# A change to a kernel

A Trainium2 kernel in raw Bass. Each change is traced through the code before it is run; then its result is given, and at the end why.

## The inputs

From the reference program:

~~~python
D_MODEL = 1024
BATCH = 1
SEQ = 512
DEPTH = 1
HEAD_DIM = 64
ATTN_WIDTH = D_MODEL // 2
N_ATTN_HEADS = ATTN_WIDTH // HEAD_DIM
N_KV_HEADS = 2
KV_WIDTH = N_KV_HEADS * HEAD_DIM
WINDOW = 128
BLOCK = 128
ROPE_THETA = 500000.0
ROTARY_DIM = HEAD_DIM // 4
POOL_WINDOWS = (2, 4, 8, 16)
N_POOL_GROUPS = len(POOL_WINDOWS)
POOL_WIDTH = D_MODEL // 2
POOL_GROUP_WIDTH = POOL_WIDTH // N_POOL_GROUPS
MIX_WIDTH = ATTN_WIDTH + POOL_WIDTH
IN_WIDTH = ATTN_WIDTH + 2 * KV_WIDTH + POOL_WIDTH
D_FF = 2816
EPS = 1e-6
DEPTH_2 = 2
CHUNK = 64
ROPE_THETA_2 = 10000.0
A_Q_HEADS = (D_MODEL // 2) // HEAD_DIM
A_KV_HEADS = A_Q_HEADS // 4
A_WINDOW = 128
A_PREV_CHUNKS = A_WINDOW // CHUNK
B_KEY_DIM = 128
B_VAL_DIM = 128
B_HEADS = (D_MODEL // 2) // B_VAL_DIM
B_BLOCK = 32
C_HEADS = D_MODEL // HEAD_DIM
C_PREV_CHUNKS = 8
REL_CLIP = 128
CONV_WIDTH = 3
A_Q_DIM = A_Q_HEADS * HEAD_DIM
A_KV_DIM = A_KV_HEADS * HEAD_DIM
B_QK_DIM = B_HEADS * B_KEY_DIM
B_V_DIM = B_HEADS * B_VAL_DIM
def setup_inputs(seed=0):
    out = dict(first_inputs(seed))
    for name, value in second_inputs(seed + 1).items():
        if name != "x":
            out[name + "_2"] = value
    return out
def setup_inputs(seed=0):
    import zlib
    import numpy as np
    out = dict(_drawn_inputs(seed))
    spreads = {}
    factors = {'sink_logits': 64.0, 'even_sinks_2': 64.0, 'hgrn_norm_w_2': 7.749, 'ffn_conv_b_2': 3.335}
    for name, (base, spread) in spreads.items():
        noise = np.random.default_rng([zlib.crc32(name.encode()), seed]).standard_normal(out[name].shape)
        drawn = base * np.exp(spread * noise) if base else spread * noise
        out[name] = jnp.asarray(drawn.astype(out[name].dtype))
    for name, factor in factors.items():
        out[name] = (out[name] * factor).astype(out[name].dtype)
    return out
~~~

## The kernel

This version passes the check below. Parts that the changes do not touch are left out, as marked.

~~~python
import concourse.bass as bass
import numpy as np
from concourse import mybir
from contextlib import ExitStack
F32 = mybir.dt.float32
F32R = mybir.dt.float32r
U32 = mybir.dt.uint32
ALU = mybir.AluOpType
ACT = mybir.ActivationFunctionType
P = 128
T = 512
D = 1024
KD = D // P
# ... lines 14 to 19 left out
PAIR = 2 * KD * P
# ... lines 21 to 24 left out
PAD = 8
# ... lines 26 to 31 left out
COL = {}
_c = 0
for _name, _n in _VECS:
    COL[_name] = _c
    _c += _n
NVEC = _c
class Stage:
    def __init__(self, name, kind, pairs, groups, evac, first=0):
        self.name, self.kind, self.pairs, self.groups, self.evac = name, kind, pairs, groups, evac
        self.first = first
# ... lines 42 to 47 left out
STAGES = [
# ... lines 49 to 57 left out
PAIR_TILES = []
for _s in STAGES:
    _s.q0, _s.g0, _s.p0 = _q, _g, _p
# ... lines 61 to 65 left out
BY = {s.name: s for s in STAGES}
for _n, _x, _r in (("up1", 0, 0), ("in1", 1, 1), ("up2", 2, 2), ("in2", 3, 4), ("up3", 4, 6), ("in3", 5, 8), ("up4", 6, 10)):
    BY[_n].x_index, BY[_n].stat = _x, _r
for _n, _x, _r, _v, _f in (("down1", 1, 1, "mix_norm", 0.5), ("out1", 2, 2, "ffn2_norm", 1.0), ("down2", None, 3, None, 0.5),
                           ("out2", None, 5, None, 1.0), ("down3", None, 7, None, 1.0), ("out3", None, 9, None, 1.0),
                           ("down4", None, 11, None, 1.0)):
    BY[_n].x_index, BY[_n].stat, BY[_n].next_norm, BY[_n].factor = _x, _r, (COL[_v] if _v else None), _f
NW = COL["norm_w_2"]
BARRIERS = {
    "down2": dict(kind="final", col=COL["final_norm"], next_col=NW + 0 * KD, x_index=3, stat=4, h0=0),
    "out2": dict(kind="post", col=NW + 1 * KD, next_col=NW + 2 * KD, x_index=4, stat=6, h0=8),
    "down3": dict(kind="post", col=NW + 3 * KD, next_col=NW + 4 * KD, x_index=5, stat=8, h0=16),
    "out3": dict(kind="post", col=NW + 5 * KD, next_col=NW + 6 * KD, x_index=6, stat=10, h0=24),
# ... lines 79 to 87 stand in the diff
    dict(heads=8, grouped=True, back=1, ahead=0, q=16, k=20, v=21),
]
for _i, _a in enumerate(ATTENTIONS):
# ... lines 91 to 96 left out
def wait(eng, sem, count):
    if not isinstance(count, int) or count > 0:
        eng.wait_ge(sem, count)
def chunk(t, m, width=T):
    if isinstance(m, int):
        return t[:, m * width:(m + 1) * width]
    return t[:, bass.ds(m * width, width)]
def column(t, c):
    return t[:, c:c + 1] if isinstance(c, int) else t[:, bass.ds(c, 1)]
def repeat(eng, n, body, first=0, last=0):
    first = min(first, n)
# ... lines 108 to 118 left out
def build(nc, x_t, vecs, weights, mixer_consts, pool_tab, small_consts, pool_w, sinks, rel_bias, out_t, scratch, skew, stop=None):
# ... lines 120 to 122 left out
    with ExitStack() as ctx:
        base = nc.sbuf_base
        place = [(base + 31) // 32 * 32]
        ROOM = T * 4
# ... lines 127 to 132 left out
        def sem(name):
            return ctx.enter_context(nc.semaphore(name))
        act_at = place[0]
# ... lines 136 to 139 left out
        raw = new("raw", 2 * PAIR)
        w_hi = new("w_hi", 2 * PAIR, F32R)
        w_lo = new("w_lo", 2 * PAIR, F32R)
        gate = new("gate", T)
# ... lines 144 to 150 left out
        vec = new("vec", NVEC)
# ... lines 152 to 156 left out
        ident, mean_d, mean_head = small[:, 0:P], small[:, P:2 * P], small[:, 2 * P:3 * P]
        proj = at("proj", [P, 24 * T], F32, act_at)
        mconst = at("mconst", [P, 4 * T], F32, act_at + 24 * ROOM)
        mix_hi = act[:, 28 * T:36 * T]
        mix_lo = act[:, 36 * T:44 * T]
# ... lines 162 to 168 left out
        xs = lambda n, words, k: at(n, [P, words], F32, x_at + k * ROOM)
# ... lines 170 to 173 left out
        near = [xs(f"near{k}", T, k) for k in range(6, 12)]
        score = near[:2] + [spare[2]]
# ... lines 176 to 188 stand in the diff
        s_t = up_at("s_t", 2 * T, 20)
        osq = up_at("osq", T, 22)
        reset = up_at("reset", T, 23)
        ring = up_at("ring", 9 * T, 0)
        weigh = up_at("weigh", 4 * T, 9)
        turned = up_at("turned", 4 * T, 13)
        v_turned = up_at("v_turned", 2 * T, 17)
        biases = up_at("biases", 4 * T, 19)
        mask3 = up_at("mask3", P, 23)
        ps = ctx.enter_context(nc.psum_tensor("ps", [P, 8 * T], F32))
        bank = lambda b, n=1: ps[:, b * T:(b + n) * T]
        STATS_BANK, WARM_BANK = 4, 7
        SCORE_BANK, TURN_BANK = 4, 6
        raw_landed = [sem(f"raw_landed{k}") for k in range(2)]
# ... lines 203 to 208 stand in the diff
        gate_ready = sem("gate_ready")
        gated_ready = sem("gated_ready")
        prod_ready = sem("prod_ready")
# ... lines 212 to 227 left out
        mix_hi_ready = sem("mix_hi_ready")
        mix_ready = sem("mix_ready")
# ... lines 230 to 232 left out
        const_landed = sem("const_landed")
# ... lines 234 to 250 left out
        pool_diff = sem("pool_diff")
        pool_ps = sem("pool_ps")
# ... lines 253 to 266 left out
        g_rope_read = sem("g_rope_read")
        g_rope_done = sem("g_rope_done")
        g_swapped = sem("g_swapped")
# ... lines 270 to 402 left out
        def attention_dve(eng, a, link):
# ... lines 404 to 407 left out
            def rotated(out, plain, turned, done, count):
                link(eng.tensor_tensor(rot_a[:, :], plain, cos, ALU.mult))
                link(eng.tensor_tensor(rot_b[:, :], turned, sin, ALU.mult))
                eng.tensor_tensor(out, rot_a[:, :], rot_b[:, :], ALU.add).then_inc(done, 1)
# ... lines 412 to 419 left out
            for step in range(len(units) + LAG_MIX + 1):
# ... lines 421 to 428 left out
                if step < len(units):
                    c, hh, n, lo, nk = units[step]
                    k = stat_col(c, hh, n)
                    eng.wait_ge(scores_ps, u0 + step + 1)
                    if step >= 3:
                        eng.wait_ge(probs, u0 + step - 2)
# ... lines 435 to 440 left out
                c, e = divmod(step - 7 - LAG_MIX, 8)
                if e == 0 and 0 <= c < nc_:
                    eng.wait_ge(mix_hi_ready, KD * a + c + 1)
                    eng.tensor_tensor(chunk(mix_lo, c), bank(5 + c % 2), chunk(mix_hi, c).bitcast(F32), ALU.subtract)\
                        .then_inc(mix_ready, 1)
                c, e = divmod(step - AHEAD[a], 8)
                if e == 0 and 0 <= c < nc_ - 1:
                    rotate(c + 1)
# ... lines 449 to 455 stand in the diff
                eng.tensor_tensor(pool_e[:, :], csum[:, PAD + half:PAD + half + T + 1], csum[:, PAD - half:PAD - half + T + 1],
                                  ALU.subtract).then_inc(csum_used, 1)
# ... lines 458 to 460 left out
                eng.tensor_tensor(gated[:, :], pool_e[:, 0:T], pool_e[:, 1:T + 1], ALU.add).then_inc(pool_step, 1)
                eng.wait_ge(pool_step, 2 * g + 2)
                eng.tensor_tensor(own, gated[:, :], own, ALU.subtract).then_inc(pool_diff, 1)
        def skewed(hd):
            return skew[hd, 0:5 * P * P].rearrange("(p w) -> p w", w=5 * P)[:, P - 1:P - 1 + T]
        def bias_gpsimd(eng):
            for hd in range(16):
                own = chunk(biases, hd % 4)
                if hd == 0:
                    eng.wait_ge(table_landed, 64)
                    eng.wait_ge(const_landed, 48)
                if hd >= 4:
                    eng.wait_ge(w_max, 8 * (hd // 2 - 1))
                eng.dma_start(own, skewed(hd)).then_inc(bias_landed[hd % 2], 16)
                eng.wait_ge(bias_landed[hd % 2], 16 * (hd // 2 + 1))
                eng.tensor_scalar(own, own, 8.0, None, ALU.mult).then_inc(bias_scaled, 1)
                eng.wait_ge(bias_scaled, hd + 1)
                eng.tensor_tensor(own[:, 3 * P:T], own[:, 3 * P:T], mask3[:, :], ALU.add).then_inc(bias_ready, 1)
        IN3, OUT3 = BY["in3"], BY["out3"]
# ... lines 480 to 485 left out
        def wait_tile(eng, st, i):
            ends = st.tile_ends()
            if ends[i] % (2 * KD) == 0:
                eng.wait_ge(pair_done, st.q0 + ends[i] // (2 * KD))
            else:
                eng.wait_ge(part_done, st.p0 + sum(e % (2 * KD) > 0 for e in ends[:i + 1]))
        STEPS = KD * NB
        def keys(c, n):
            return (3 * c + 1) % 9 * T, (n + 1) * P
        def pair_bank(c):
            return bank(1 + c % 2 * 2)
# ... lines 497 to 500 left out
        def row_col(u, hh=0, n=1):
# ... lines 502 to 568 left out
        def slot_dve(eng, i, link):
# ... lines 570 to 590 left out
            if n == 0 and 0 <= c < KD:
                eng.wait_ge(w_mix_hi, c + 1)
                eng.tensor_tensor(chunk(mix_lo, c), pair_bank(c), chunk(mix_hi, c).bitcast(F32), ALU.subtract).then_inc(w_mix, 1)
# ... lines 594 to 599 left out
        def grouped_pe(pe, a, i):
# ... lines 601 to 611 left out
            if 0 <= i < GSTEPS:
                c, n, lo, hi = steps[i]
                if n == 0:
                    pe.wait_ge(g_rope_done, c + 2)
                    pe.wait_ge(g_swapped, 32)
                if i >= 1:
# ... lines 618 to 624 stand in the diff
            u = i - 3
            if 0 <= u < GSTEPS:
                c, n, lo, hi = steps[u]
                pe.wait_ge(g_copied, u + 1)
# ... lines 629 to 635 stand in the diff
                        ins = pe.matmul(pair_bank(c)[64 * hh:64 * hh + 64, n * P:(n + 1) * P], g_vtok[:, vc:vc + 64],
                                        g_turned_at(u)[:, hh, j * P:(j + 1) * P], start=j == 0, stop=j == hi - lo)
                ins.then_inc(g_weighed, 1)
        def grouped_act(eng, a, i):
            steps = GROUPED[a]
            u = i - 2
            if 0 <= u < GSTEPS:
# ... lines 643 to 648 left out
                eng.activation(g_turned_at(u)[:, :, 0:w], both[:, :, 0:w], ACT.Copy).then_inc(g_copied, 1)
            c, n = divmod(i - 7, NB)
            if n == 0 and 0 <= c < 4:
                eng.wait_ge(g_weighed, NB * (c + 1))
                eng.activation(chunk(mix_hi, c), pair_bank(c), ACT.Copy).then_inc(mix_hi_ready, 1)
# ... lines 654 to 660 left out
        def grouped_dve(eng, a, i, link):
# ... lines 662 to 672 left out
            if 0 <= i < GSTEPS:
# ... lines 674 to 676 left out
                for hh in range(2):
                    s = 8 * a + 2 * c + hh
                    eng.tensor_copy(exps_at(i, hh)[:, w:w + 1], neg_sink[:, s:s + 1])
                    eng.tensor_tensor_reduce(out=exps_at(i, hh)[:, 0:w], in0=bank(SCORE_BANK + hh)[:, 0:w],
                                             in1=key_bias(n, lo, hi - lo + 1), scale=-0.125, scalar=neg_sink[:, s:s + 1],
# ... lines 682 to 688 stand in the diff
            pe.matmul(bank(2 * ((st.g0 + j) % 2)), perm, chunk(proj, j), start=True, stop=True).then_inc(g_rope_ps, 1)
        def rope_dve(eng, st, j, r, link):
            eng.tensor_tensor(up[:, :], chunk(proj, j), cos, ALU.mult)
            eng.wait_ge(g_rope_ps, r + 1)
# ... lines 693 to 707 stand in the diff
        def hgrn_transpose(pe, src):
            for hd in range(4):
                for n in range(NB):
                    ins = pe.transpose(bank(4 + hd)[:, n * P:(n + 1) * P], src[:, hd * T + n * P:hd * T + (n + 1) * P], ident)
                ins.then_inc(hg_tp, 1)
        def hgrn_pe(pe):
            pe.wait_ge(mix_ready, KD + 4)
# ... lines 715 to 786 left out
        def hgrn_act(eng):
            def split(hd):
                eng.wait_ge(hg_norm, hd + 1)
                eng.activation(chunk(mix_hi, 4 + hd), up[:, :], ACT.Copy).then_inc(mix_hi_ready, 1)
# ... lines 791 to 845 left out
        def hgrn_dve(eng, link):
# ... lines 847 to 871 left out
            for hd in range(4):
# ... lines 873 to 875 left out
                for b in range(NHB - 1):
                    grp, r = divmod(b, 4)
                    add = bank(1 + r)[:, grp * P:(grp + 1) * P]
# ... lines 879 to 900 left out
        def _(sp):
            sp.dma_start(vec[:, :], vecs).then_inc(vec_landed, 16)
            sp.dma_start(small[:, :], small_consts).then_inc(vec_landed, 16)
            for st in stages:
                src = weights[st.name]
                def load(i, s, st=st, src=src):
                    per = 2 if st.kind == "in" else 4
# ... lines 908 to 940 left out
        def _(pe):
# ... lines 942 to 961 left out
            def stream_pe(pe, st):
                own = {2: TURN_BANK, 3: TURN_BANK + 1}
# ... lines 964 to 983 left out
            def split_pe(pe, st):
                for g in range(1, KD * KD + 1):
                    i, k, end = split_block(st, g)
                    q, t = st.q0 + (g - 1) // (2 * KD), (g - 1) % (2 * KD)
                    if t == 0:
                        pe.wait_ge(lo_rounded, q + 1)
                    if k in (0, st.first):
                        pe.wait_ge(evacuated, st.g0 + i - 1)
# ... lines 992 to 995 left out
                    if t == 2 * KD - 1:
                        last.then_inc(pair_done, 1)
# ... lines 998 to 1001 left out
            def in1_pe(pe, st):
                for g in range(1, KD * st.groups + 1):
                    j, k = divmod(g - 1, KD)
                    q = st.q0 + j // 2
                    if k == 0 and j % 2 == 0:
                        pe.wait_ge(lo_rounded, q + 1)
                    if k == 0:
                        pe.wait_ge(evacuated, st.g0 + j - 1)
                        if j - 2 in ROPED:
                            pe.wait_ge(g_rope_read, ROPED.index(j - 2) + 1)
# ... lines 1012 to 1014 left out
                    last = product(2 * ((st.g0 + j) % 2), tile_of(w_hi, q % 2, t), tile_of(w_lo, q % 2, t),
                                   chunk(x_split, k), chunk(x_split, KD + k), k == 0, k == KD - 1)
                    if k == KD - 1:
                        last.then_inc(pair_done if j % 2 else part_done, 1)
                    if g == 6:
# ... lines 1020 to 1034 stand in the diff
                for g in range(1, KD * KD + 1):
                    i, k, end = split_block(st, g)
                    q, t = st.q0 + (g - 1) // (2 * KD), (g - 1) % (2 * KD)
                    if t == 0:
                        pe.wait_ge(lo_rounded, q + 1)
                    if k in (0, st.first):
# ... lines 1041 to 1057 stand in the diff
                    hgrn_pe(pe)
                if st.name == "in1":
                    in1_pe(pe, st)
                    continue
                if st.name == "out1":
# ... lines 1063 to 1069 left out
                elif st.kind == "in":
# ... lines 1071 to 1074 left out
                    def body(i, u=2, st=st, r_hi=r_hi, r_lo=r_lo, ready=ready, mixed=mixed, stats_at=stats_at):
                        for s in range(u):
                            slot, pair_bank = (st.q0 + s) % 2, (st.g0 + s) % 2
                            wait(pe, lo_rounded, st.q0 + s + 1 + 2 * i)
                            wait(pe, evacuated, st.g0 + s - 1 + 2 * i)
                            for k in range(KD):
                                if s == 0:
                                    wait(pe, ready[0], ready[1] + k + 1)
# ... lines 1083 to 1091 left out
                            last.then_inc(pair_done, 1)
# ... lines 1093 to 1106 left out
                else:
                    a0 = KF * ("down1", "down2", "down3", "down4").index(st.name)
                    def body(i, st=st, a0=a0):
                        for mm in range(2):
                            b = 2 * ((st.g0 + mm) % 2)
                            wait(pe, evacuated, st.g0 + mm - 1 + 2 * i)
                            f = 0
                            for half in range(2):
                                s = 2 * mm + half
                                slot = (st.q0 + s) % 2
                                wait(pe, lo_rounded, st.q0 + s + 1 + 4 * i)
                                if mm == 0:
                                    wait(pe, act_ready, a0 + sum(HALF_TILES[:half + 1]))
# ... lines 1120 to 1123 left out
                                last.then_inc(pair_done, 1)
# ... lines 1125 to 1132 left out
        def round_weights(eng, q, i, per):
            slot = q % 2
            wait(eng, raw_landed[slot], 16 * (q // 2 + 1) + 8 * per * i)
            wait(eng, pair_done, q - 1 + per * i)
# ... lines 1137 to 1145 stand in the diff
        def square(eng, r, m, src, parity):
            wait_act(eng, ssum_ready, KD * r + m - 1)
            eng.activation(chunk(sq, parity), src, ACT.Square).then_inc(sq_ready, 1)
        def add_square(eng, r, m, parity):
            wait(eng, sq_ready, KD * r + m + 1)
            wait(eng, ssum_ready, KD * r + m)
            eng.tensor_tensor(ssum[:, :], ssum[:, :], chunk(sq, parity), ALU.add).then_inc(ssum_ready, 1)
        def square_apart(eng, r, m):
            eng.activation(chunk(squares, m), chunk(h, m), ACT.Square).then_inc(sq_ready, 1)
        def sum_squares(eng, r, link):
# ... lines 1156 to 1160 left out
            eng.tensor_tensor(ssum[:, :], squares[:, 0:T], squares[:, T:2 * T], ALU.add).then_inc(ssum_ready, KD)
        def round_x(eng, n, m, col):
            eng.activation(chunk(x_split, m), chunk(h, m), ACT.Copy, scale=column(vec, col + m)).then_inc(x_hi_ready, 1)
        def rest_x(eng, n, m, col):
            wait(eng, x_hi_ready, KD * n + m + 1)
            eng.scalar_tensor_tensor(chunk(x_split, KD + m), chunk(h, m), column(vec, col + m),
                                     chunk(x_split, m).bitcast(F32), ALU.mult, ALU.subtract).then_inc(x_ready, 1)
        @block.scalar
        def _(eng):
            def root(r):
                wait(eng, ms_ready, r + 1)
# ... lines 1172 to 1181 left out
            round_weights(eng, 1, 0, 0)
            for st in stages:
                if st.name == "out2":
                    attention_act(eng, 1)
                    hgrn_act(eng)
                if st.name == "in1":
# ... lines 1188 to 1214 stand in the diff
                            eng.wait_ge(evacuated, st.g0 + i + 1)
                            round_x(eng, st.x_index, m, st.next_norm)
                            square(eng, st.stat, m, chunk(h, m), m % 2)
                    continue
                if st.name == "in3":
# ... lines 1220 to 1227 stand in the diff
                if st.name == "out3":
# ... lines 1229 to 1236 stand in the diff
                            square(eng, st.stat, i - KD, chunk(y, i - KD), i % 2)
                if st.kind == "in" and st.evac in ("silu", "conv", "project"):
                    round_weights(eng, st.q0 + 2, 0, 0)
                    root(st.stat)
                f0 = KF * ("up1", "up2", "up3", "up4").index(st.name) if st.name.startswith("up") else 0
                def next_weights(i, s, per, st=st):
                    if isinstance(i, int) and st.q0 + s + per * i + 2 >= last_pair:
# ... lines 1244 to 1252 left out
                def pair_step(i, s, per, st=st, f0=f0):
                    f = s + 2 * i
                    if st.evac in ("silu", "conv"):
                        next_weights(i, s, per)
                        wait(eng, gate_ready, f0 + 1 + f)
                        eng.activation(gated[:, :], gate[:, :], ACT.Silu if st.evac == "silu" else ACT.Gelu)\
                            .then_inc(gated_ready, 1)
                    if st.evac in ("add", "hold"):
# ... lines 1261 to 1264 left out
                        for k, m in enumerate(ms):
                            if k == 0:
                                wait_act(eng, evacuated, g + 1)
# ... lines 1268 to 1273 left out
                    if st.evac in ("silu", "conv"):
                        wait_act(eng, prod_ready, f0 + 1 + f)
                        eng.activation(chunk(act, f), prod[:, :], ACT.Copy).then_inc(prod_hi, 1)
# ... lines 1277 to 1303 left out
        def _(eng):
            steps = [0]
            def link(ins):
                steps[0] += 1
                ins.then_inc(dve_step, 1)
                eng.wait_ge(dve_step, steps[0])
            def inverse(r):
                wait(eng, std_ready, r + 1)
# ... lines 1312 to 1315 left out
                wait(eng, spread, r + 1)
# ... lines 1317 to 1323 left out
            for st in stages:
# ... lines 1325 to 1327 left out
                if st.name == "in1":
# ... lines 1329 to 1331 left out
                    eng.wait_ge(pair_done, st.q0)
                    link(eng.memset(csum[:, 0:PAD + 1], 0.0))
                    for g in range(1, KD * st.groups + 1):
# ... lines 1335 to 1337 left out
                            eng.wait_ge(rstd_ready, 2)
                        grouped_dve(eng, 0, slot_of_in1(g), link)
                        if g % KD == 0:
# ... lines 1341 to 1356 stand in the diff
                    for g in range(1, KD * KD + 1):
                        grouped_dve(eng, 0, slot_of_in1(KD * IN1.groups + g), link)
                        i, _, end = split_block(st, g)
                        m = i % KD
                        if end:
                            wait_tile(eng, st, i)
                            if i >= KD:
                                eng.wait_ge(evacuated, st.g0 + m + 1)
                            eng.scalar_tensor_tensor(chunk(h, m), bank(2 * ((st.g0 + i) % 2)), st.factor, chunk(h, m), ALU.mult, ALU.add)\
                                .then_inc(evacuated, 1)
                            if i >= KD:
# ... lines 1368 to 1380 stand in the diff
                    for g in range(1, KD * st.groups + 1):
                        if g % SLOT == 0:
# ... lines 1383 to 1386 left out
                            eng.wait_ge(rstd_ready, 6)
                        for j in (0, 1, 2) if g == 3 * KD else (g // KD - 1,) if g % KD == 0 and g > 3 * KD else ():
# ... lines 1389 to 1396 stand in the diff
                    for g in range(1, KD * KD + 1):
                        if g % SLOT == 0 and g <= st.first * KD:
                            slot_dve(eng, KD * IN3.groups // SLOT + g // SLOT - 1 - SLOTS_BEFORE, link)
                        i, _, end = split_block(st, g)
                        m = i % KD
                        if end:
                            wait_tile(eng, st, i)
                            b = 2 * ((st.g0 + i) % 2)
                            if i < KD:
                                eng.tensor_copy(chunk(y, m), bank(b)).then_inc(evacuated, 1)
                            else:
                                eng.wait_ge(evacuated, st.g0 + m + 1)
# ... lines 1409 to 1416 stand in the diff
                    inverse(st.stat)
                    eng.tensor_copy(rstd[:, :], bank(STATS_BANK)).then_inc(rstd_ready, 1)
                    eng.wait_ge(rstd_ready, ("up1", "in1", "up2", "in2", "up3", "in3", "up4").index(st.name) + 1)
                if st.evac in ("add", "hold"):
                    link(eng.memset(ssum[:, :], 0.0))
                f0 = KF * ("up1", "up2", "up3", "up4").index(st.name) if st.name.startswith("up") else 0
# ... lines 1423 to 1435 left out
                def pair_step(i, s, per, st=st, f0=f0, conv0=conv0, layer=layer):
# ... lines 1437 to 1439 left out
                    if st.evac in ("silu", "conv"):
                        wait(eng, pair_done, done)
                        if st.evac == "silu":
                            eng.tensor_tensor(gate[:, :], bank(b), rstd[:, :], ALU.mult).then_inc(gate_ready, 1)
                            eng.tensor_tensor(up[:, :], bank(b + 1), rstd[:, :], ALU.mult).then_inc(evacuated, 1)
                        else:
                            eng.tensor_tensor(shifted[:, 2:], bank(b), rstd[:, :], ALU.mult).then_inc(u_ready, 1)
                            eng.tensor_tensor(up[:, :], bank(b + 1), rstd[:, :], ALU.mult).then_inc(evacuated, 1)
# ... lines 1448 to 1450 left out
                            wait(eng, u_ready, conv0 + 1 + f)
                            eng.tensor_scalar(prod[:, :], shifted[:, 2:], tap[2], cb, ALU.mult, ALU.add)\
                                .then_inc(conv_a, 1)
                            wait(eng, conv_a, conv0 + 1 + f)
                            eng.scalar_tensor_tensor(gate[:, :], shifted[:, 1:T + 1], tap[1], prod[:, :], ALU.mult, ALU.add)\
                                .then_inc(conv_b, 1)
                            wait(eng, conv_b, conv0 + 1 + f)
# ... lines 1458 to 1525 left out
        def _(eng):
# ... lines 1527 to 1536 left out
            for st in stages:
                if st.name == "in3":
                    eng.wait_ge(pair_done, st.q0)
                    eng.dma_start(mask3[:, :], mixer_consts[2][:, 2 * T:2 * T + P]).then_inc(const_landed, 16)
                    bias_gpsimd(eng)
                if st.name in IN:
                    eng.wait_ge(pair_done, st.q0)
                    a = IN.index(st.name)
                    eng.dma_start(mconst[:, :], mixer_consts[a]).then_inc(const_landed, 16)
                    if a == 0:
                        eng.dma_start(ptab[:, :], pool_tab).then_inc(tab_landed, 16)
                        eng.dma_start(pw[:, :], pool_w).then_inc(tab_landed, 16)
                if st.name == "out1":
                    pool_gpsimd(eng)
                if st.name in BARRIERS and BARRIERS[st.name]["kind"] == "post":
                    bar = BARRIERS[st.name]
                    for m in range(KD):
                        wait(eng, scaled_ready, bar["h0"] - 8 + m + 1)
                        eng.tensor_tensor(chunk(h, m), chunk(h, m), (gate, gated)[m % 2][:, :], ALU.add).then_inc(h_ready, 1)
            if stop is not None:
                eng.wait_ge(evacuated, stages[-1].g0 + stages[-1].groups)
# ... lines 1558 to 1561 left out
def lay_out(inputs):
    a = {k: np.asarray(v) for k, v in inputs.items()}
    feat = lambda v: v.reshape(-1, P).T
    x_t = a["x"][0].T.reshape(KD, P, T).transpose(1, 0, 2).reshape(P, KD * T)
    vecs = np.concatenate([feat(a[n].reshape(-1)) for n, _ in _VECS], axis=1)
    def tiles(w):
        k, m = w.shape
# ... lines 1569 to 1575 stand in the diff
    def twin(g, u):
        return pairs(np.stack([tiles(g), tiles(u)], axis=1).reshape(2 * KF, P, D))
    w = {}
# ... lines 1579 to 1585 stand in the diff
    w["out2"] = pairs(tiles(a["even_w_out_2"][0]))
# ... lines 1587 to 1593 stand in the diff
    arrays["pool_w"] = a["pool_w"][0].transpose(1, 0, 2).reshape(P, 4 * P)
    arrays["sinks"] = np.concatenate([a["sink_logits"][0], a["even_sinks_2"][0]]).reshape(1, 16)
    arrays["rel_bias"] = a["odd_rel_bias_2"][0][:, ::-1]
# ... lines 1597 to 1660 left out
~~~

## The check

Each version is built for the chip and then run in the instruction-level simulator with its race detector on. The run must end, and the outputs must be finite and agree with the reference within bounds. A version can fail by a data race, a semaphore race, a deadlock, NaN or inf, wrong values, a read of memory that it has not written, or a refusal by the build. The simulator fills memory that was never written with NaN and refuses most reads of bytes that still belong to an earlier tile. The race detector takes semaphore waits and drains, with what follows from them, as order. Queue order serves between TensorE's matmuls and transposes, except in the row-tile case below; on another engine it does not order a compute instruction's write after an earlier compute instruction's read, whatever the distance. It also counts as data races, when nothing orders them, two engines on one PSUM bank and 32-partition quadrant, reads included; two matmuls from different row tiles of one tiling mode into one bank and quadrant; and two Pool instructions in which different Q7 cores both read or both write the same 16 partitions, the cores being counted from each operand's start partition. A wait on an engine's compute instruction covers its earlier compute instructions. Most reads of SBUF or PSUM bytes last written under another tensor's name are refused, padding included.

## Change 1, to the kernel above

~~~diff
--- before.py
+++ after.py
@@ -79,9 +79,18 @@
     "down4": dict(kind="post", col=NW + 7 * KD, next_col=None, x_index=None, stat=None, h0=32),
 }
 IN2_ORDER = [*range(10, 14), *range(6, 10), *range(18, 22), *range(14, 18), *range(0, 6)]
-IN1_ORDER = [4, 0, 5, 1, 2, 3, 6, 7, 8, 9]
+IN1_ORDER = [6, 7, 8, 9, 4, 0, 1, 5, 2, 3]
 IN3_ORDER = [t for c in range(KD) for t in (c, KD + c, 2 * KD + c)]
 SLOT = 6
+WOVEN = (("in1", "out1"), ("in3", "out3"))
+def pieces_at(first, second, step):
+    if step < 2 * KD or step >= 2 * KD * (first.pairs + second.pairs) or step % 4:
+        return None
+    return first.q0 + step // (2 * KD) + 1, step % (2 * KD) // 4
+PIECED = [p[0] for a, b in WOVEN for g in range(2 * KD * (BY[a].pairs + BY[b].pairs))
+          for p in [pieces_at(BY[a], BY[b], g)] if p and p[1] == 0]
+def whole_rounds(q):
+    return q + 1 - sum(p <= q for p in PIECED)
 SLOTS_BEFORE = 4
 ATTENTIONS = [
     dict(heads=8, grouped=True, back=1, ahead=1, q=0, k=4, v=5),
@@ -176,13 +185,13 @@
         prob = near[2:] + [spare[3]]
         prob_t = xs("prob_t", 2 * T, 12)
         up_at = lambda n, words, k: at(n, [P, words], F32, act_at + k * ROOM)
-        pool_at = act_at + 15 * ROOM
+        pool_at = act_at + 14 * ROOM
         pw = at("pw", [P, 4 * P], F32, pool_at)
         ptab = at("ptab", [P, 4 * TAIL], F32, pool_at + ROOM)
         csum = at("csum", [P, T + 1 + 2 * PAD], F32, pool_at + 6 * ROOM)
         pool_e = at("pool_e", [P, T + 1], F32, pool_at + 8 * ROOM)
-        g_vtok, g_swap, g_exps = up_at("g_vtok", T, 10), up_at("g_swap", T, 11), up_at("g_exps", 4 * T, 32)
-        g_turned = [up_at("g_turned0", 2 * T, 12), up_at("g_turned1", 2 * T, 42)]
+        g_vtok, g_swap, g_exps = up_at("g_vtok", T, 10), up_at("g_swap", T, 11), up_at("g_exps", 4 * T, 16)
+        g_turned = [up_at("g_turned0", 2 * T, 12), up_at("g_turned1", 2 * T, 20)]
         hf, hq, hg, hv = (proj[:, k * T:(k + 4) * T] for k in (0, 4, 8, 12))
         he, hk, hc = up_at("he", 4 * T, 28), up_at("hk", 4 * T, 32), up_at("hc", 4 * T, 40)
         state = [xs("state0", 4 * T, 8), xs("state1", 4 * T, 12)]
@@ -203,6 +212,7 @@
         x_landed = [sem(f"x_landed{k}") for k in range(X_LOADS)]
         vec_landed = sem("vec_landed")
         hi_rounded = sem("hi_rounded")
+        hi_piece = sem("hi_piece")
         lo_rounded = sem("lo_rounded")
         pair_done = sem("pair_done")
         evacuated = sem("evacuated")
@@ -449,7 +459,7 @@
         def pool_gpsimd(eng):
             for g, w in enumerate(POOL_WINDOWS):
                 half = w // 2
-                own = chunk(proj, 6 + g)
+                own = chunk(proj, g)
                 eng.wait_ge(csum_done, g + 1)
                 eng.wait_ge(tab_landed, 32)
                 wait(eng, pool_diff, g)
@@ -618,7 +628,7 @@
                     pe.wait_ge(g_max, 2 * i)
                 for hh in range(2):
                     rows = slice(64 * hh, 64 * hh + 64)
-                    keys = chunk(proj, 0) if hh == c // 2 else g_swap
+                    keys = chunk(proj, ROPED[0]) if hh == c // 2 else g_swap
                     ins = pe.matmul(bank(SCORE_BANK + hh)[:, 0:(hi - lo + 1) * P], chunk(proj, q[c])[rows, n * P:(n + 1) * P],
                                     keys[rows, lo * P:(hi + 1) * P], start=True, stop=True)
                 ins.then_inc(g_scores, 1)
@@ -629,7 +639,7 @@
                 if n == 0:
                     pe.wait_ge(g_v_done, 1)
                     if c >= 2:
-                        pe.wait_ge(mix_ready, c - 1)
+                        pe.wait_ge(mix_ready, 4 + c - 1)
                 for j in range(hi - lo + 1):
                     vc = (lo + j) * P + 64 * (c // 2)
                     for hh in range(2):
@@ -682,7 +692,7 @@
                                              op0=ALU.add, op1=ALU.min, accum_out=NEG[:, row_col(i, hh)]).then_inc(g_max, 1)
             c, n = divmod(i - 7, NB)
             if n == 0 and 0 <= c < 4:
-                eng.wait_ge(mix_hi_ready, c + 1)
+                eng.wait_ge(mix_hi_ready, 4 + c + 1)
                 eng.tensor_tensor(chunk(mix_lo, c), pair_bank(c), chunk(mix_hi, c).bitcast(F32), ALU.subtract).then_inc(mix_ready, 1)
         def rope_pe(pe, st, j):
             pe.wait_ge(evacuated, st.g0 + j + 1)
@@ -693,15 +703,16 @@
             eng.tensor_tensor(prod[:, :], bank(2 * ((st.g0 + j) % 2)), sin, ALU.mult).then_inc(g_rope_read, 1)
             eng.wait_ge(g_rope_read, r + 1)
             eng.tensor_tensor(chunk(proj, j), up[:, :], prod[:, :], ALU.add).then_inc(g_rope_done, 1)
-        QUERIES = [[1, 3, 4, 5]]
-        ROPED = [0, 1, 3, 4, 5]
+        QUERIES = [[5, 6, 8, 9]]
+        VALUES = 7
+        ROPED = [4, 5, 6, 8, 9]
         IN1, OUT1 = BY["in1"], BY["out1"]
         def slot_of_in1(g):
-            return (g - 25) // 3 if g >= 25 and (g - 25) % 3 == 0 else -1
+            return (g - 58) // 3 if g >= 58 and (g - 58) % 3 == 0 else -1
         def window_sums(eng, st, g, link):
             if g:
                 eng.wait_ge(csum_used, g)
-            link(eng.tensor_tensor_scan(csum[:, PAD + 1:PAD + 1 + T], gate[:, :], chunk(proj, 6 + g), 0.0, ALU.mult, ALU.add))
+            link(eng.tensor_tensor_scan(csum[:, PAD + 1:PAD + 1 + T], gate[:, :], chunk(proj, g), 0.0, ALU.mult, ALU.add))
             eng.tensor_copy(csum[:, PAD + 1 + T:], csum[:, PAD + T:PAD + T + 1].to_broadcast([P, PAD])).then_inc(csum_done, 1)
         def state_col(b):
             return slice((b - 1) * P, b * P)
@@ -1020,15 +1031,18 @@
                         mean_squares(st.stat)
                     if g == 9:
                         spread_roots(st.stat)
-                    if g == 13:
-                        pe.wait_ge(const_landed, 16)
-                        rope_pe(pe, st, 0)
-                    if k == 2 and j - 1 in ROPED[1:]:
+                    if g in (22, 30, 38, 46):
+                        p = (g - 22) // KD
+                        pe.wait_ge(pool_diff, p + 1)
+                        pe.matmul(bank(4 + p), pw[:, p * P:(p + 1) * P], chunk(proj, p), start=True, stop=True).then_inc(pool_ps, 1)
+                    if k == 2 and j - 1 in ROPED:
+                        if j - 1 == ROPED[0]:
+                            pe.wait_ge(const_landed, 16)
                         rope_pe(pe, st, j - 1)
-                    if g == 27:
-                        pe.wait_ge(evacuated, st.g0 + 3)
+                    if g == 66:
+                        pe.wait_ge(evacuated, st.g0 + VALUES + 1)
                         for n in range(NB):
-                            ins = pe.transpose(pair_bank(0)[:, n * P:(n + 1) * P], chunk(proj, 2)[:, n * P:(n + 1) * P], ident)
+                            ins = pe.transpose(pair_bank(0)[:, n * P:(n + 1) * P], chunk(proj, VALUES)[:, n * P:(n + 1) * P], ident)
                         ins.then_inc(g_v_ps, 1)
                     grouped_pe(pe, 0, slot_of_in1(g))
             def out1_pe(pe, st):
@@ -1041,17 +1055,14 @@
                         pe.wait_ge(evacuated, st.g0 + i - 1)
                     if i in (0, KD):
                         pe.wait_ge(mix_ready, k + 1)
+                    m = (k + 4) % KD
                     last = product(2 * ((st.g0 + i) % 2), tile_of(w_hi, q % 2, t), tile_of(w_lo, q % 2, t),
-                                   chunk(mix_hi, k), chunk(mix_lo, k), k in (0, st.first), end)
+                                   chunk(mix_hi, m), chunk(mix_lo, m), k in (0, st.first), end)
                     if t == 2 * KD - 1:
                         last.then_inc(pair_done, 1)
                     elif end:
                         last.then_inc(part_done, 1)
                     grouped_pe(pe, 0, slot_of_in1(KD * IN1.groups + g))
-                    if g in (10, 15, 20, 26):
-                        p = (10, 15, 20, 26).index(g)
-                        pe.wait_ge(pool_diff, p + 1)
-                        pe.matmul(bank(4 + p), pw[:, p * P:(p + 1) * P], chunk(proj, 6 + p), start=True, stop=True).then_inc(pool_ps, 1)
             for st in stages:
                 if st.name == "out2":
                     attention_pe(pe, 1)
@@ -1137,9 +1148,28 @@
             n = PAIR_TILES[q] * P
             w = slice(slot * PAIR, slot * PAIR + n)
             eng.activation(w_hi[:, w], raw[:, w], ACT.Copy).then_inc(hi_rounded, 1)
+        def piece_of(q, p):
+            n = PAIR_TILES[q] * P // 4
+            return slice(q % 2 * PAIR + p * n, q % 2 * PAIR + (p + 1) * n)
+        def round_piece(eng, piece):
+            if piece:
+                q, p = piece
+                if p == 0:
+                    eng.wait_ge(raw_landed[q % 2], 16 * (q // 2 + 1))
+                    eng.wait_ge(pair_done, q - 1)
+                w = piece_of(q, p)
+                eng.activation(w_hi[:, w], raw[:, w], ACT.Copy).then_inc(hi_piece, 1)
+        def rest_piece(eng, piece):
+            if piece:
+                q, p = piece
+                eng.wait_ge(hi_piece, 4 * PIECED.index(q) + p + 1)
+                w = piece_of(q, p)
+                ins = eng.tensor_tensor(w_lo[:, w], raw[:, w], w_hi[:, w].bitcast(F32), ALU.subtract)
+                if p == 3:
+                    ins.then_inc(lo_rounded, 1)
         def rest_weights(eng, q, i, per):
             slot = q % 2
-            wait(eng, hi_rounded, q + 1 + per * i)
+            wait(eng, hi_rounded, whole_rounds(q) + per * i)
             n = PAIR_TILES[q] * P
             w = slice(slot * PAIR, slot * PAIR + n)
             eng.tensor_tensor(w_lo[:, w], raw[:, w], w_hi[:, w].bitcast(F32), ALU.subtract).then_inc(lo_rounded, 1)
@@ -1188,27 +1218,28 @@
                     for g in range(1, KD * st.groups + 1):
                         if g == 7:
                             root(st.stat)
-                        if g == 17:
+                        if g in (23, 31, 39, 47):
+                            p = (g - 23) // KD
+                            eng.wait_ge(pool_ps, p + 1)
+                            eng.activation(chunk(mix_hi, 4 + p), bank(4 + p), ACT.Copy, scale=column(vec, COL["pool_scale"] + p))\
+                                .then_inc(mix_hi_ready, 1)
+                        if g == 47:
                             eng.wait_ge(g_rope_done, 1)
                             for hh in range(2):
-                                eng.dma_start(g_swap[64 * hh:64 * hh + 64, :], chunk(proj, 0)[64 - 64 * hh:128 - 64 * hh, :]).then_inc(g_swapped, 16)
-                        if g == 28:
+                                own = chunk(proj, ROPED[0])[64 - 64 * hh:128 - 64 * hh, :]
+                                eng.dma_start(g_swap[64 * hh:64 * hh + 64, :], own).then_inc(g_swapped, 16)
+                        if g == 66:
                             eng.wait_ge(g_v_ps, 1)
                             eng.activation(g_vtok[:, :], pair_bank(0), ACT.Copy).then_inc(g_v_done, 1)
                         grouped_act(eng, 0, slot_of_in1(g))
-                        if g % (2 * KD) == 0:
-                            round_weights(eng, st.q0 + g // (2 * KD) + 1, 0, 0)
+                        round_piece(eng, pieces_at(IN1, OUT1, g))
                     continue
                 if st.name == "out1":
                     for g in range(1, KD * KD + 1):
                         grouped_act(eng, 0, slot_of_in1(KD * IN1.groups + g))
-                        if g % (2 * KD) == 0:
-                            round_weights(eng, st.q0 + g // (2 * KD) + 1, 0, 0)
-                        if g in (11, 16, 21, 27):
-                            p = (11, 16, 21, 27).index(g)
-                            eng.wait_ge(pool_ps, p + 1)
-                            eng.activation(chunk(mix_hi, 4 + p), bank(4 + p), ACT.Copy, scale=column(vec, COL["pool_scale"] + p))\
-                                .then_inc(mix_hi_ready, 1)
+                        round_piece(eng, pieces_at(IN1, OUT1, KD * IN1.groups + g))
+                        if g == KD * KD:
+                            round_weights(eng, st.q0 + st.pairs + 1, 0, 0)
                         i, _, end = split_block(st, g)
                         if end and i >= KD:
                             m = i - KD
@@ -1220,8 +1251,7 @@
                     for g in range(1, KD * st.groups + 1):
                         if g % SLOT == 0:
                             slot_act(eng, g // SLOT - 1 - SLOTS_BEFORE)
-                        if g % (2 * KD) == 0:
-                            round_weights(eng, st.q0 + g // (2 * KD) + 1, 0, 0)
+                        round_piece(eng, pieces_at(IN3, OUT3, g))
                         if g == 2 * KD + 2:
                             root(st.stat)
                     continue
@@ -1229,8 +1259,7 @@
                     for g in range(1, KD * KD + 1):
                         if g % SLOT == 0 and g <= st.first * KD:
                             slot_act(eng, KD * IN3.groups // SLOT + g // SLOT - 1 - SLOTS_BEFORE)
-                        if g % (2 * KD) == 0 and g < KD * KD:
-                            round_weights(eng, st.q0 + g // (2 * KD) + 1, 0, 0)
+                        round_piece(eng, pieces_at(IN3, OUT3, KD * IN3.groups + g))
                         i, _, end = split_block(st, g)
                         if end and i >= KD:
                             eng.wait_ge(evacuated, st.g0 + i + 1)
@@ -1341,16 +1370,20 @@
                             j = g // KD - 1
                             wait_tile(eng, st, j)
                             eng.tensor_tensor(chunk(proj, j), bank(2 * ((st.g0 + j) % 2)), rstd[:, :], ALU.mult).then_inc(evacuated, 1)
-                            if j >= 6:
+                            if j < 4:
                                 eng.wait_ge(evacuated, st.g0 + j + 1)
-                                window_sums(eng, st, j - 6, link)
+                                window_sums(eng, st, j, link)
+                        if g in (24, 32, 40, 48):
+                            p = (g - 24) // KD
+                            eng.wait_ge(mix_hi_ready, p + 1)
+                            eng.scalar_tensor_tensor(chunk(mix_lo, 4 + p), bank(4 + p), column(vec, COL["pool_scale"] + p),
+                                                     chunk(mix_hi, 4 + p).bitcast(F32), ALU.mult, ALU.subtract).then_inc(mix_ready, 1)
                         if g % KD == 3 and g // KD - 1 in ROPED:
-                            if g // KD == 1:
+                            if g // KD - 1 == ROPED[0]:
                                 eng.wait_ge(const_landed, 16)
                             eng.wait_ge(evacuated, st.g0 + g // KD)
                             rope_dve(eng, st, g // KD - 1, ROPED.index(g // KD - 1), link)
-                        if g % (2 * KD) == 0:
-                            rest_weights(eng, st.q0 + g // (2 * KD) + 1, 0, 0)
+                        rest_piece(eng, pieces_at(IN1, OUT1, g - 2))
                     continue
                 if st.name == "out1":
                     link(eng.memset(ssum[:, :], 0.0))
@@ -1368,13 +1401,9 @@
                                 rest_x(eng, st.x_index, m, st.next_norm)
                                 if m:
                                     add_square(eng, st.stat, m - 1, (m - 1) % 2)
-                        if g in (12, 17, 22, 28):
-                            p = (12, 17, 22, 28).index(g)
-                            eng.wait_ge(mix_hi_ready, 4 + p + 1)
-                            eng.scalar_tensor_tensor(chunk(mix_lo, 4 + p), bank(4 + p), column(vec, COL["pool_scale"] + p),
-                                                     chunk(mix_hi, 4 + p).bitcast(F32), ALU.mult, ALU.subtract).then_inc(mix_ready, 1)
-                        if g % (2 * KD) == 0:
-                            rest_weights(eng, st.q0 + g // (2 * KD) + 1, 0, 0)
+                        rest_piece(eng, pieces_at(IN1, OUT1, KD * IN1.groups + g - 2))
+                        if g == KD * KD:
+                            rest_weights(eng, st.q0 + st.pairs + 1, 0, 0)
                     add_square(eng, st.stat, KD - 1, (KD - 1) % 2)
                     continue
                 if st.name == "in3":
@@ -1389,8 +1418,7 @@
                             wait_tile(eng, st, j)
                             b = {2: TURN_BANK, 3: TURN_BANK + 1}.get(j, 2 * ((st.g0 + j) % 2))
                             eng.tensor_tensor(chunk(ring, j % 9), bank(b), rstd[:, :], ALU.mult).then_inc(evacuated, 1)
-                        if g % (2 * KD) == 0:
-                            rest_weights(eng, st.q0 + g // (2 * KD) + 1, 0, 0)
+                        rest_piece(eng, pieces_at(IN3, OUT3, g - 2))
                     continue
                 if st.name == "out3":
                     link(eng.memset(ssum[:, :], 0.0))
@@ -1409,8 +1437,7 @@
                                 eng.tensor_tensor(chunk(y, m), bank(b), chunk(y, m), ALU.add).then_inc(evacuated, 1)
                                 if m:
                                     add_square(eng, st.stat, m - 1, (m - 1) % 2)
-                        if g % (2 * KD) == 0 and g < KD * KD:
-                            rest_weights(eng, st.q0 + g // (2 * KD) + 1, 0, 0)
+                        rest_piece(eng, pieces_at(IN3, OUT3, KD * IN3.groups + g - 2))
                     add_square(eng, st.stat, KD - 1, (KD - 1) % 2)
                 if st.kind == "in" and st.evac in ("silu", "conv", "project"):
                     rest_weights(eng, st.q0 + 2, 0, 0)
@@ -1569,7 +1596,8 @@
         return w.reshape(k // P, P, m // P, P).transpose(2, 1, 0, 3).reshape(m // P, P, k)
     def pairs(t):
         return t.reshape(-1, 2, P, t.shape[-1]).transpose(0, 2, 1, 3).reshape(-1, P, 2 * t.shape[-1])
-    def split(t, first):
+    def split(t, first, order):
+        t = t.reshape(-1, P, KD, P)[:, :, order].reshape(-1, P, D)
         both = [t[:, :, :first * P], t[:, :, first * P:]]
         cols = [b.transpose(1, 0, 2).reshape(P, -1) for b in both]
         return np.concatenate(cols, axis=1).reshape(P, -1, PAIR).transpose(1, 0, 2)
@@ -1579,7 +1607,7 @@
     w["up1"] = twin(a["ffn1_w_gate"][0], a["ffn1_w_up"][0])
     w["down1"] = tiles(a["ffn1_w_down"][0])
     w["in1"] = pairs(tiles(a["w_in"][0])[IN1_ORDER])
-    w["out1"] = split(tiles(a["w_out"][0]), BY["out1"].first)
+    w["out1"] = split(tiles(a["w_out"][0]), BY["out1"].first, [4, 5, 6, 7, 0, 1, 2, 3])
     w["up2"] = twin(a["ffn2_w_gate"][0], a["ffn2_w_up"][0])
     w["down2"] = tiles(a["ffn2_w_down"][0])
     w["in2"] = pairs(tiles(a["even_w_in_2"][0])[IN2_ORDER])
@@ -1587,7 +1615,7 @@
     w["up3"] = twin(a["ffn_w_up_2"][0][:, :F], a["ffn_w_up_2"][0][:, F:])
     w["down3"] = tiles(a["ffn_w_down_2"][0])
     w["in3"] = pairs(tiles(a["odd_w_in_2"][0])[IN3_ORDER])
-    w["out3"] = split(tiles(a["odd_w_out_2"][0]), BY["out3"].first)
+    w["out3"] = split(tiles(a["odd_w_out_2"][0]), BY["out3"].first, [0, 1, 2, 3, 4, 5, 6, 7])
     w["up4"] = twin(a["ffn_w_up_2"][1][:, :F], a["ffn_w_up_2"][1][:, F:])
     w["down4"] = tiles(a["ffn_w_down_2"][1])
     arrays = {"x_t": x_t, "vecs": vecs, **{f"w_{n}": v for n, v in w.items()}}
~~~

### Trace

1. The diff, hunk by hunk.
- IN1_ORDER is reordered. proj tiles 0-3 become pool, 4 keys, 5 and 6 queries, 7 values, 8 and 9 queries. `WOVEN`, `pieces_at`, `PIECED` and `whole_rounds` are added.
- `pool_at` goes from slot 15 to 14, so pw is at 14, ptab from 15, csum at 20 and pool_e at 22. g_exps goes from 32 to 16, g_turned1 from 42 to 20.
- Semaphore `hi_piece` is added.
- Pool reads proj g. Keys come from ROPED[0]. The mix_ready and mix_hi_ready thresholds gain 4.
- QUERIES, VALUES, ROPED and `slot_of_in1` (58 instead of 25) change. window_sums reads proj g.
- In in1_pe, the pool matmuls move to g 22, 30, 38, 46 (banks 4-7), the separate rope of tile 0 goes, and the value transposes move to g=66.
- out1_pe takes chunks in the order m=(k+4)%KD. Its pool block is gone.
- Piece rounding is added on ScalarE and VectorE for in1, out1, in3 and out3. Pool evacuation moves to g 23 and 24 onward.
- `split` takes an order, and the out1 weights are permuted.

2. Does the moved memory collide? proj tiles 0-9, g_vtok 10, g_swap 11 and g_turned0 12-13 stand clear of pw at 14. csum has 529 words from slot 20, and pool_e has 513 words from 22, ending one word into 23 and short of mconst at 24. g_exps 16-19 lies over ptab, and g_turned1 20-21 lies over csum. The first g_exps write is at slot 0, g=58. VectorE at g=48 has waited mix_hi_ready 4. That follows `pe.wait_ge(pool_diff, p + 1)` with p=3 through pool_ps, and pool_diff 4 is the last Pool instruction of `pool_gpsimd`, covering the earlier reads of ptab and csum. The reuse is ordered.

3. mix_hi chunks 4-7 are slots 32-35 and mix_lo chunks 4-7 are slots 40-43. The old g_exps and g_turned1 sat there. They have left, so early pool results survive.

4. Can the pool chain block itself? p=0: VectorE evacuates tile 0 at g=8, csum_done 1 follows, Pool gives pool_diff 1, PE runs at g=22, ScalarE at 23, VectorE at 24. p=3: csum_done 4 comes at g=32, PE runs at 46, ScalarE at 47, VectorE at 48. Pool reaches `pool_gpsimd` without a printed wait on out1. No cycle is visible.

5. Banks: bank 4 is the stats bank. The rstd copy precedes tile 0's evacuation, hence pool_diff 1 and the matmul at g=22. Scores reuse banks 4 and 5 at g=58, where PE waits `g_rope_done` at c+2=2. That comes from VectorE at g=51, after its g=48 read of bank 7, and ScalarE's reads precede through mix_hi_ready. Ordered. WARM_BANK uses lie in lines left out.

6. Piece rounding, first trips. Step 16 gives (q0+2, 0), steps 20, 24 and 28 give pieces 1-3. ScalarE waits pair_done q0+1, which g=16 gives. VectorE handles them at g 18, 22, 26, 30, and lo_rounded rises before PE's g=33 needs q0+3. Middle: step 80 is VectorE's out1 g=2, since in1 ended at 78 and out1 begins at 79. Last, with out1's 4 pairs: step 140 gives q=out1.q0+4, handled at combined g=142 of 144. Then `round_weights(eng, st.q0 + st.pairs + 1, 0, 0)` takes the next pair. `whole_rounds` subtracts the pieced pairs from hi_rounded. The counts agree.

7. out1 order: k=0..3 reads m=4..7, the pool chunks, whose mix_ready values are 1-4. k=4..7 reads m=0..3, with values 5-8. `split` uses [4,5,6,7,0,1,2,3]. Consistent.

8. Now the rotations: does every entry of `ROPED = [4, 5, 6, 8, 9]` get its trip? PE does `if k == 2 and j - 1 in ROPED`, with j, k = divmod(g-1, 8). Tile 4 is at j=5, g=43. Tile 5 is at g=51, tile 6 at g=59, tile 8 at j=9, g=75. Tile 9 needs j=10, g=83.

9. The loop is `for g in range(1, KD * st.groups + 1)`. IN1_ORDER has ten tiles, so groups is 10 and the last g is 80, with j=9. `rope_pe` for tile 9 is not reached. On VectorE, `if g % KD == 3 and g // KD - 1 in ROPED` also needs g=83, in a loop of the same bound that ends at 80. The old list ended at tile 5, g=51, inside the loop, and the removed g==13 block served only old tile 0.

10. Might out1 do it? out1_pe's body is printed in full: lo_rounded, evacuated and mix_ready waits, the product, the increments and `grouped_pe`. It holds no rope. The VectorE out1 body calls grouped_dve, evacuations and rest_piece. Lines 601-611 and 662-672, inside the grouped functions, are left out. They are unchanged, though, and in the version before, the in1 code already issued all five rotations and their five g_rope_done increments. A fifth rotation hidden there would have been a sixth before.

11. Who needs the fifth? `grouped_pe` has `if n == 0: pe.wait_ge(g_rope_done, c + 2)`. Steps run c=0..3 by n=0..3, 16 in all, as `0 <= c < 4` beside divmod(i - 7, NB) confirms. i=0 wants 2 (g=51, reached). i=4 at g=70 wants 3 (g=59, reached). i=8 at g=82 wants 4 (g=75, reached). i=12 at g=58+36=94, out1's g=14, wants 5. VectorE has given 4 and gives no more, so PE stands on that wait. VectorE and ScalarE then stop at their next wait for PE's scores or copies. The query tile 9 would be unrotated besides, but no value gets that far.

12. Does a race come earlier? out1 group 0 uses the bank of tile 8, whose rope product VectorE reads at g=75. Its wait evacuated g0-1 covers only the g=72 evacuation. grouped_pe's slot 7 at g=79 waits g_max 14, which VectorE gives at slot 6, g=76, after that read, so the bank is free. `up` and `prod` are rewritten at g=51 after g=43's reads, and `eng.wait_ge(evacuated, st.g0 + g // KD)` awaits the g=48 instruction, which covers g=43's. w_hi pieces are written after pair_done q-1, and w_lo pieces after hi_piece. These close.

13. Weighing: memory reuse, banks, pieces and weight order hold on the printed lines. The missing rotation of tile 9 is certain on every schedule, and the wait for g_rope_done 5 can never be met. The forecast is a hang of PE in out1, at slot 12 of the woven attention.

Verdict before the run: it deadlocks (chance of passing: 3 in 100).

### Result

The version deadlocked.

~~~text
DeadlockException: Deadlock detected!
simulate(): machine quiescent with 21 timeline(s) still parked — deadlock:
  core 0 I-10394: parked on SemWait { wait: SyncWait { sync_type: semaphore, id: 110, ant_name: Some("pair_done"), wait_mode: sem_ge_imm, wait_value: Some(85), wait_reg: None }, receive_overhead_ns: 8 }
  core 0 I-10584: parked on SemWait { wait: SyncWait { sync_type: semaphore, id: 109, ant_name: Some("lo_rounded"), wait_mode: sem_ge_reg, wait_value: None, wait_reg: Some("SP_tmp_234") }, receive_overhead_ns: 0 }
  core 0 I-1526: parked on SemWait { wait: SyncWait { sync_type: semaphore, id: 172, ant_name: Some("g_rope_done"), wait_mode: sem_ge_imm, wait_value: Some(5), wait_reg: None }, receive_overhead_ns: 12 }
  core 0 I-6167: parked on SemWait { wait: SyncWait { sync_type: semaphore, id: 177, ant_name: Some("g_max"), wait_mode: sem_ge_imm, wait_value: Some(25), wait_reg: None }, receive_overhead_ns: 8 }
  core 0 I-8064: parked on SemWait { wait: SyncWait { sync_type: semaphore, id: 176, ant_name: Some("g_scores"), wait_mode: sem_ge_imm, wait_value: Some(13), wait_reg: None }, receive_overhead_ns: 7 }
[cut]
~~~

## Trying a fix

Steps 8 to 11 found it: `g_rope_done` 5 is the wait of slot 12, and `g_scores` 13 and `g_max` 25 trail it. Tile 9's rotation must come at out1's g=3 on both engines, and out1's group 1, in tile 9's bank, must wait `g_rope_read` 5.

~~~diff
--- before.py
+++ after.py
@@ -1056,4 +1056,6 @@
                     if i in (0, KD):
                         pe.wait_ge(mix_ready, k + 1)
+                    if i == 1 and k == 0:
+                        pe.wait_ge(g_rope_read, len(ROPED))
                     m = (k + 4) % KD
                     last = product(2 * ((st.g0 + i) % 2), tile_of(w_hi, q % 2, t), tile_of(w_lo, q % 2, t),
@@ -1063,4 +1065,6 @@
                     elif end:
                         last.then_inc(part_done, 1)
+                    if g == 3:
+                        rope_pe(pe, IN1, ROPED[-1])
                     grouped_pe(pe, 0, slot_of_in1(KD * IN1.groups + g))
             for st in stages:
@@ -1390,4 +1394,7 @@
                     for g in range(1, KD * KD + 1):
                         grouped_dve(eng, 0, slot_of_in1(KD * IN1.groups + g), link)
+                        if g == 3:
+                            eng.wait_ge(evacuated, IN1.g0 + IN1.groups)
+                            rope_dve(eng, IN1, ROPED[-1], len(ROPED) - 1, link)
                         i, _, end = split_block(st, g)
                         m = i % KD
~~~

The fifth rotation at combined g=83 precedes slot 12 at g=94, so `g_rope_done` reaches 5. Group 1 likely starts at g=5, and VectorE's g=3 needs nothing PE issues later, so the new wait closes no cycle. The `evacuated` wait covers `proj` and the reuse of `up` and `prod`. A second fault after the hang, in left-out grouped lines or uses of `WARM_BANK`, is the main risk. Chance of passing: 85 in 100.

The patched version passed the check.

The run confirms that nothing else on this path fails the check; it tests no hunk alone, and the patched version was not run on a chip. The patch cures the fault and undoes no line of the change. Its `evacuated` wait on VectorE adds no order: out1's linked `memset` of `ssum` already waits past tile 9's evacuation. The wait of group 1 for `g_rope_read` 5 is needed, since VectorE reads the rotation's product from the bank that group 1 writes.

## Why change 1 failed

A wait like these can be met only if the increments that the code issues add up to what it asks for, and here the code issues four, of 1 each, for a wait of five. Before the change the highest entry of `ROPED` was 5, so every delayed trip fell well inside in1's loop. The Trainium skill's "Debugging Trainium Hangs" counts unsatisfiable semaphore waits as a cause of hangs, so a chip would hang too (not run).

The trace in hindsight. The forecast was right. Steps 8 to 11 decided it, and they hold but for one clause of step 11: ScalarE does not stop at a wait for PE. The parked wait for `g_max` 25 is for an increment that VectorE gives, and VectorE stands at `g_scores` 13. Step 10 met left-out lines in the grouped functions and argued from the earlier five increments; the parked wait settles that no hidden rotation exists there. Step 4 relied on no printed wait before the Pool work, and step 5 set `WARM_BANK` aside unseen. The deadlock report settles step 4, since PE takes its wait for `pool_diff` 4 at g=46 and parked only later, at slot 12. It left step 5 open; the patched version passed, so the check finds no conflict in bank 7.

To carry over. When tiles are reordered under a loop that does delayed work for tile j during tile j + 1, check that the last listed tile still gets its trip, and count the increments against the highest wait.
